# A change to a kernel

A Trainium2 kernel in Tile. Each change is traced through the code before it is run; then its result is given, and at the end why.

## The inputs

From the reference program:

~~~python
D_MODEL = 1024
BATCH = 1
SEQ = 1024
DEPTH = 2
DEC_BATCH = 8
DEC_SEQ = 16
PAST_LEN = 512
CHUNK = 64
HEAD_DIM = 64
Q_BLOCK = 128
H_A = 8
FORGET_BIAS_INIT = 3.0
H_B = 8
B_LEFT_CHUNKS = 8
B_REL_CLIP = 128
H_C = 16
HKV_C = 2
G_C = H_C // HKV_C
WINDOW = 128
C_LEFT_CHUNKS = WINDOW // CHUNK
T5_BUCKETS = 32
T5_MAX_DIST = 128
D_FF = -(-8 * D_MODEL // (3 * 256)) * 256
EPS = 1e-6
N_EVEN = (DEPTH + 1) // 2
N_ODD = DEPTH // 2
W_A = H_A * HEAD_DIM
W_B = H_B * HEAD_DIM
EVEN_IN = 3 * W_A + 3 * W_B + H_A
ODD_IN = (H_C + 2 * HKV_C) * HEAD_DIM
kernel_name = 'fox_chunkband_swa_sink_stream_step'
_drawn_inputs = setup_inputs
def setup_inputs(seed: int = 0) -> dict:
    key = jax.random.key(seed)
    ks = iter(jax.random.split(key, 32))
    def nrm(shape, scale=1.0):
        return jax.random.normal(next(ks), shape, jnp.float32) * scale
    lb = min(B_LEFT_CHUNKS * CHUNK, PAST_LEN)
    lc = min(C_LEFT_CHUNKS * CHUNK, PAST_LEN)
    return {
        'x_prompt': nrm((BATCH, SEQ, D_MODEL)),
        'x_sample': nrm((DEC_BATCH, DEC_SEQ, D_MODEL)),
        'cache_a_k': nrm((N_EVEN, DEC_BATCH, PAST_LEN, H_A, HEAD_DIM)),
        'cache_a_v': nrm((N_EVEN, DEC_BATCH, PAST_LEN, H_A, HEAD_DIM)),
        'cache_a_logf': jax.nn.log_sigmoid(FORGET_BIAS_INIT + nrm((N_EVEN, DEC_BATCH, PAST_LEN, H_A))),
        'cache_b_k': nrm((N_EVEN, DEC_BATCH, lb, H_B, HEAD_DIM)),
        'cache_b_v': nrm((N_EVEN, DEC_BATCH, lb, H_B, HEAD_DIM)),
        'cache_c_k': nrm((N_ODD, DEC_BATCH, lc, HKV_C, HEAD_DIM)),
        'cache_c_v': nrm((N_ODD, DEC_BATCH, lc, HKV_C, HEAD_DIM)),
        'norm_mix': 1.0 + nrm((DEPTH, D_MODEL), 0.05),
        'norm_ffn': 1.0 + nrm((DEPTH, D_MODEL), 0.05),
        'norm_final': 1.0 + nrm((D_MODEL,), 0.05),
        'w_in_even': nrm((N_EVEN, D_MODEL, EVEN_IN), D_MODEL ** -0.5),
        'b_forget': FORGET_BIAS_INIT + nrm((N_EVEN, H_A), 0.5),
        'rel_bias_b': nrm((N_EVEN, 2 * B_REL_CLIP + 1, H_B), 0.1),
        'w_out_even': nrm((N_EVEN, W_A + W_B, D_MODEL), (W_A + W_B) ** -0.5),
        'w_in_odd': nrm((N_ODD, D_MODEL, ODD_IN), D_MODEL ** -0.5),
        'sinks_c': nrm((N_ODD, H_C), 0.5),
        'w_out_odd': nrm((N_ODD, H_C * HEAD_DIM, D_MODEL), (H_C * HEAD_DIM) ** -0.5),
        't5_bias': nrm((T5_BUCKETS, H_C), 0.1),
        'w_ffn_in': nrm((DEPTH, D_MODEL, 2 * D_FF), D_MODEL ** -0.5),
        'w_ffn_out': nrm((DEPTH, D_FF, D_MODEL), D_FF ** -0.5),
    }
def setup_inputs(seed=0):
    import zlib
    import numpy as np
    out = dict(_drawn_inputs(seed))
    spreads = {}
    factors = {'rel_bias_b': 7.75, 'sinks_c': 8.0, 't5_bias': 5.037}
    for name, (base, spread) in spreads.items():
        noise = np.random.default_rng([zlib.crc32(name.encode()), seed]).standard_normal(out[name].shape)
        drawn = base * np.exp(spread * noise) if base else spread * noise
        out[name] = __import__('jax').numpy.asarray(drawn.astype(out[name].dtype))
    for name, factor in factors.items():
        out[name] = (out[name] * factor).astype(out[name].dtype)
    return out
~~~

## The kernel

This version passes the check below. Parts that the changes do not touch are left out, as marked.

~~~python
from contextlib import ExitStack
import numpy as np
import concourse.bacc as bacc
import concourse.bass as bass
import concourse.tile as tile
from concourse import bass_utils, mybir
from concourse._compat import with_exitstack
from concourse.masks import make_identity
F32 = mybir.dt.float32
F32R = mybir.dt.float32r
BF16 = mybir.dt.bfloat16
AF = mybir.ActivationFunctionType
# ... lines 13 to 15 left out
P = 128
D = 1024
KT = D // P
NP = 1024
NS = 128
T = NP + NS
CHUNKS = [(0, 384), (384, 768), (768, T)]
FIRST = [(0, 128), (128, 384), (384, 768), (768, T)]
HALF = T // 2
QW = HALF // 2
HD = 64
FF = 2816
NF = FF // P
PAST = 512
SK = PAST + 16
CK = 128 + 16
VW = 264
# ... lines 33 to 49 left out
def model(ctx: ExitStack, tc: tile.TileContext, I, O):
    nc = tc.nc
    V, A, G, S, E = nc.vector, nc.scalar, nc.gpsimd, nc.sync, nc.tensor
    cons = ctx.enter_context(tc.tile_pool(name="cons", bufs=1))
    dr = ctx.enter_context(tc.tile_pool(name="dr", bufs=1, space=DRAM))
    def sb(name, side="left"):
# ... lines 56 to 58 left out
    wp = ctx.enter_context(sb("w"))
# ... lines 60 to 76 left out
    qs = {k: dr.tile([8, P, NP], F32, name=f"qs_{k}") for k in "ab"}
    kh = {k: dr.tile([512, NP], F32, name=f"kh_{k}") for k in "ab"}
    kl = {k: dr.tile([512, NP], F32, name=f"kl_{k}") for k in "ab"}
    kh["c"] = dr.tile([P, NP], F32, name="kh_c")
    kl["c"] = dr.tile([P, NP], F32, name="kl_c")
    vs = {k: dr.tile([P, 8, 8, P], F32, name=f"vs_{k}") for k in "ab"}
    vs["c"] = dr.tile([P, 8, 2, P], F32, name="vs_c")
    qsm = {k: dr.tile([P, 4, NS], F32, name=f"qsm_{k}") for k in "ab"}
    ksm = {k: dr.tile([P, 4, NS], F32, name=f"ksm_{k}") for k in "ab"}
    vsm = {k: dr.tile([NS, 512], F32, name=f"vsm_{k}") for k in "ab"}
    qsm["c"] = dr.tile([16, HD, NS], F32, name="qsm_c")
    ksm["c"] = dr.tile([P, NS], F32, name="ksm_c")
    vsm["c"] = dr.tile([NS, P], F32, name="vsm_c")
    cpd = dr.tile([8, NP], F32, name="cpd")
    lsd = dr.tile([8, NS], F32, name="lsd")
    csd = dr.tile([64, SK], F32, name="csd")
    od = [dr.tile([KT, P, T], F32, name=f"od_{i}") for i in range(2)]
    xd = dr.tile([2, P, KT, HALF], F32, name="xd")
    hd = dr.tile([4, P, T], F32, name="hd")
    hds = dr.tile([NF // 2, 7, P, HALF], F32, name="hds")
    uid = [0]
    def nm(s):
        uid[0] += 1
        return f"{s}_{uid[0]}"
# ... lines 101 to 104 left out
    def load_constants():
        S.dma_start(gains, I["gains"])
        mraw = wp.tile([P, 4 * VW], F32, name="mraw", tag="wr", bufs=3)[:, :P + 16]
        S.dma_start(mraw, I["masks"])
        V.tensor_copy(maskb, mraw[:, :P])
        V.tensor_copy(mask16, mraw[:, P:])
        S.dma_start(bfg, I["bforget"])
        S.dma_start(nsink, I["sinks"])
        V.tensor_scalar(nsink, nsink, -1.0, None, ALU.mult)
    def raw_weights(src):
        n = int(np.prod(src.shape[1:]))
        raw = wp.tile([P, 4 * VW], F32, name=nm("wr"), tag="wr", bufs=3)
        S.dma_start(raw[:, :n], src)
        return raw[:, :n]
    def parts(raw, other=None, eng=G):
        op, bufs = other or (wp, 3)
        hl = op.tile([P, 2, D if other else 4 * VW], F32R, name=nm("wh"), tag="wh", bufs=bufs)
# ... lines 122 to 124 left out
    def weights(src, shape, other=None, eng=G):
        f = lambda t: t.rearrange("p (a b) -> p a b", b=shape[1])
        return tuple(f(t) for t in parts(raw_weights(src), other, eng))
    def passes(out, wts, acts, first=True, last=True, seen=False):
        n = len(wts)
        for i, ((wh_, wl_), (xh_, xl_)) in enumerate(zip(wts, acts)):
# ... lines 131 to 133 left out
    def add_square(pool, st, k, src, eng=G, tag="ta"):
# ... lines 135 to 141 left out
        if 0 < k < KT - 1:
            eng.tensor_tensor(st["acc"], st["acc"], sq, ALU.add)
# ... lines 144 to 147 left out
    def norm_rstd(pool, st):
# ... lines 149 to 151 left out
        A.activation(r0, o, AF.Sqrt, bias=eps, scale=1.0 / D)
        V.tensor_scalar(ms, o, 1.0 / D, eps, ALU.mult, ALU.add)
        V.reciprocal(r0, r0)
        V.tensor_tensor(ms, ms, r0, ALU.mult)
        V.scalar_tensor_tensor(ms, ms, -0.5, r0, ALU.mult, ALU.mult)
        st["rs"] = rs = tl("rs", "rs", 2)
        V.scalar_tensor_tensor(rs, ms, 1.5, r0, ALU.add, ALU.mult)
    def scaled(out, src, k, gi, rs):
        V.scalar_tensor_tensor(out, src, gains[:, gi, k:k + 1], rs, ALU.mult, ALU.mult)
# ... lines 161 to 178 left out
    def chunk_steps(src, act, get, finish, pieces, w=None):
        st = {"w": w} if w else {}
        def part(ci, g):
# ... lines 182 to 191 left out
            if g == pieces - 1:
                finish(st.pop(("o", ci)), c0, c1)
        return [[((c[3] - c[2]) * 10 // pieces, lambda ci=ci, g=g: part(ci, g)) for g in range(pieces)]
                for ci, c in enumerate(act)]
    def proj_q(src, act, pool, dst_heads, dst_sample, w=None):
        def finish(o, c0, c1):
            w = min(c1, NP) - c0
# ... lines 199 to 201 left out
            V.scalar_tensor_tensor(ql_[:, :w], o[:, :w], -SCALE, qh_[:, :w], ALU.mult, ALU.subtract)
            for r in range(2):
                S.dma_start(dst_heads[r][0:HD, c0:c0 + w], f32(qh_)[r * HD:(r + 1) * HD, :w])
                S.dma_start(dst_heads[r][HD:P, c0:c0 + w], f32(ql_)[r * HD:(r + 1) * HD, :w])
            if c1 > NP:
                qf = pool.tile([P, NS], F32, name=nm("qf"), tag="qf", bufs=1)
                A.activation(qf, o[:, w:w + NS], AF.Copy, scale=-SCALE)
                S.dma_start(dst_sample, qf)
        return chunk_steps(src, act, ps_any, finish, 1, w)
    def proj_qc(j, act, pool, tiles):
        def finish(o, c0, c1):
            if c0 == 0:
                tiles[j] = pool.tile([P, 2, NP], F32R, name=nm("q"), tag="q", bufs=2)
            w = min(c1, NP) - c0
            for r in range(2):
                a, b = slice(r * HD, (r + 1) * HD), slice((1 - r) * HD, (2 - r) * HD)
                hi = tiles[j][a, r, c0:c0 + w]
                A.activation(hi, o[a, :w], AF.Copy, scale=-SCALE)
                V.scalar_tensor_tensor(tiles[j][b, r, c0:c0 + w], o[a, :w], -SCALE, hi, ALU.mult, ALU.subtract)
            if c1 > NP:
                qf = pool.tile([P, NS], F32, name=nm("qf"), tag="qf", bufs=1)
                A.activation(qf, o[:, w:w + NS], AF.Copy, scale=-SCALE)
                S.dma_start(qsm["c"][2 * j:2 * j + 2], qf)
        return [s_ for l in chunk_steps(I["w_qc"][j], act, lambda: ps("m"), finish, 4) for s_ in l]
    def proj_k(src, act, pool, out, dst_hi, dst_lo, dst_sample):
        def finish(o, c0, c1):
            w = min(c1, NP) - c0
# ... lines 229 to 231 left out
            kh_ = pool.tile([P, c1 - c0], F32R, name=nm("khs"), tag="sth", bufs=2)
            kl_ = pool.tile([P, c1 - c0], F32R, name=nm("kls"), tag="stl", bufs=2)
            A.copy(kh_[:, :w], o[:, :w])
            V.tensor_tensor(kl_[:, :w], o[:, :w], kh_[:, :w], ALU.subtract)
            S.dma_start(dst_hi[:, c0:c0 + w], f32(kh_)[:, :w])
            S.dma_start(dst_lo[:, c0:c0 + w], f32(kl_)[:, :w])
            if c1 > NP:
                S.dma_start(dst_sample, kf[:, w:w + NS])
        return chunk_steps(src, act, ps_any, finish, 1)
    def proj_v(srcs, width, act, pool, nh, dst_out, dst_hl, dst_sample, gate=None):
# ... lines 242 to 244 left out
        nv = nh * HD
        for tt in range(T // P):
# ... lines 247 to 258 left out
            if gate is not None:
                V.tensor_tensor(gate[:, tt * 8:(tt + 1) * 8], o[:, 256:264], bfg, ALU.add)
            if tt < NP // P:
                vt = pool.tile([P, 4, P], F32R, name=nm("vt"), tag="vt", bufs=2)
                ov = o[:, :nv].rearrange("p (h d) -> p h d", d=HD)
                A.copy(vt[:, :nh, 0:HD], ov)
                V.tensor_tensor(vt[:, :nh, HD:P], ov, vt[:, :nh, 0:HD], ALU.subtract)
                S.dma_start(dst_hl(tt), f32(vt)[:, :nh, :])
            else:
                S.dma_start(dst_sample, vf[:, :nv])
    def proj_vt(src, act, pool, out, dst_hl, dst_sample):
        full = pool.tile([P, T], F32, name="vtf")
        done = [0]
        def finish(o, c0, c1):
# ... lines 273 to 275 left out
            while (done[0] + 1) * P <= c1:
# ... lines 277 to 280 left out
                if tt < NP // P:
                    vt = pool.tile([P, 2, P], F32R, name=nm("vt"), tag="vt", bufs=2)
                    ov = pt[:, c].rearrange("p (h d) -> p h d", d=HD)
                    A.copy(vt[:, :, 0:HD], ov)
                    V.tensor_tensor(vt[:, :, HD:P], ov, vt[:, :, 0:HD], ALU.subtract)
                    S.dma_start(dst_hl[:, tt], f32(vt))
                else:
                    vn = pool.tile([P, P], F32, name=nm("vn"), tag="vn", bufs=1)
                    A.copy(vn, pt[:, c])
                    S.dma_start(dst_sample, vn)
        return chunk_steps(src, act, ps_any, finish, 1)
    def softmax(pool, t, segs, n, mins):
        for i, (sp, c0, c1, bias) in enumerate(segs):
            init = mins[:, i - 1:i] if i else BIG
            V.tensor_tensor_reduce(t[:, c0:c1], sp, bias, 1.0, init, ALU.add, ALU.min, mins[:, i:i + 1])
        m = mins[:, len(segs) - 1:len(segs)]
        den = mins[:, 2:3]
        A.activation(t[:, :n], t[:, :n], AF.Exp, bias=m, scale=-1.0, accum_out=den)
        rd = mins[:, 3:4]
        V.reciprocal(rd, den)
        return rd
    def attn_load(pool, kind, h):
        q = pool.tile([P, NP], F32R, name=nm("q"), tag="q", bufs=2)
        kh_ = pool.tile([P, NP], F32R, name=nm("kh"), tag="kh", bufs=2)
        kl_ = pool.tile([P, NP], F32R, name=nm("kl"), tag="kl", bufs=2)
        v = pool.tile([P, 8, P], F32R, name=nm("v"), tag="v", bufs=2)
        S.dma_start(f32(q), qs[kind][h])
        for r in range(2):
            S.dma_start(f32(kh_)[r * HD:(r + 1) * HD], kh[kind][h * HD:(h + 1) * HD])
            S.dma_start(f32(kl_)[r * HD:(r + 1) * HD], kl[kind][h * HD:(h + 1) * HD])
        S.dma_start(f32(v), vs[kind][:, :, h, :])
        bt = pool.tile([P, NP], F32, name=nm("bt"), tag="bt", bufs=2)
        if kind == "a":
            S.dma_start(bt, cpd[h:h + 1, :].broadcast_to([P, NP]))
        else:
# ... lines 316 to 323 stand in the diff
            bias = pool.tile([P, NP], F32, name=nm("bq"), tag="bq", bufs=2)
            G.tensor_tensor(bias[:, :n], bt[:, :n], cqp[:, tq, h:h + 1].to_broadcast([P, n]),
# ... lines 326 to 332 stand in the diff
        for c0, c1 in split(n):
            sp = ps("s")
            w = c1 - c0
            k0 = kb0 * P + c0
            E.matmul(sp[:, :w], qt, kh_[:, k0:k0 + w], start=True, stop=False)
            dg = kind == "a" and c1 == n
            E.matmul(sp[:, :w], qt, kl_[:, k0:k0 + w], start=False, stop=not dg)
            if dg:
                E.matmul(sp[:, w - P:w], identb, maskb, start=False, stop=True)
            segs.append((sp[:, :w], c0, c1, bias[:, c0:c1]))
        un[tq] = kb0, t, softmax(pool, t, segs, n, mins)
    def transpose_step(pool, i, j, un):
        te, to = 2 * i, 2 * i + 1
        pt = ps("t")
        ph = pool.tile([P, 2, 256], F32R, name=nm("ph"), tag="ph", bufs=4)
        pl = pool.tile([P, 2, 256], F32R, name=nm("pl"), tag="pl", bufs=4)
        cols = []
        for jj in range(2):
            kb = un["b0"] + j + jj
            for s_, tq in ((0, to), (1, te)):
                kb0, tl, _ = un[tq]
                col = jj * 256 + s_ * P
                if kb0 <= kb <= tq:
                    cols.append(col)
                    E.transpose(pt[:, col:col + P], tl[:, (kb - kb0) * P:(kb - kb0 + 1) * P], ident)
                else:
                    for z in (ph, pl):
                        G.memset(f32(z)[:, jj, s_ * P:(s_ + 1) * P], 0.0)
        lo_, hi_ = cols[0], cols[-1] + P
        fh = ph.rearrange("p a b -> p (a b)")[:, lo_:hi_]
        fl = pl.rearrange("p a b -> p (a b)")[:, lo_:hi_]
# ... lines 364 to 371 stand in the diff
        ph, pl = un.pop(("p", j))
        for jj in range(2):
            vb = v[:, un["b0"] + j + jj, :]
            E.matmul(op[:, :256], vb, ph[:, jj, :], start=j + jj == 0, stop=False)
# ... lines 376 to 393 stand in the diff
        while any(p < len(l) for p, l in zip(pos, lists)):
            i = min((i for i, l in enumerate(lists) if pos[i] < len(l)),
                    key=lambda i: (done[i] + lists[i][pos[i]][0] / 2) / tot[i])
            out.append(lists[i][pos[i]])
            done[i] += out[-1][0]
            pos[i] += 1
        return out
    def run(steps):
# ... lines 402 to 419 stand in the diff
                    ts = [(4 * 109, lambda i=i, j=j, un=un: transpose_step(late["p"], i, j, un))
                          for j in range(0, nb, 2)]
                    vs_ = [(4 * 109, lambda kind=kind, h=h, i=i, j=j, nb=nb, un=un:
                            value_step(late["p"], kind, h, i, j, nb, un)) for j in range(0, nb, 2)]
                    ap.append((ts, vs_))
        vals = [z for _, v in ap for z in v]
        seq, n = [], 0
        for ts, _ in ap:
            seq.append([])
            for z in ts:
                seq[-1].append(z)
                if n > 1:
# ... lines 432 to 464 stand in the diff
                G.tensor_tensor(bias, bias, cqs[:, b:b + 1].to_broadcast([P, SK]), ALU.subtract)
                G.tensor_tensor(bias[:, PAST:], bias[:, PAST:], mask16, ALU.add)
# ... lines 467 to 472 stand in the diff
            for p in range(4):
                E.matmul(sp[p * 32:(p + 1) * 32], qbd[b % 2][:, p], un["kt"][:, p, c0:c1], start=True, stop=True)
            un["s"].append((sp, c0, c1, un["bias"][:, c0:c1]))
            if c == 1:
                un["t"] = t = pool.tile([P, SK], F32, name=nm("st"), tag="st", bufs=2)
                mins = pool.tile([P, 4], F32, name=nm("smins"), tag="mins", bufs=6)
                un["rd"] = softmax(pool, t, un["s"], SK, mins)
        def trans(un):
            un["p"] = pts = pool.tile([P, 5, P], F32, name=nm("spt"), tag="spt", bufs=1)
            pt = ps("t")
            for kb in range(4):
                E.transpose(pt[:, kb * P:(kb + 1) * P], un["t"][:, kb * P:(kb + 1) * P], ident)
            A.copy(pts[:, 0:4, :].rearrange("p a b -> p (a b)"), pt)
            un["o"] = pt = ps("o")
            E.transpose(pt[:16, 256:384], un["t"][:, PAST:SK], ident)
            A.copy(pts[:16, 4, :], pt[:16, 256:384])
        def values(un):
            op, pts = un["o"], un["p"]
            for kb in range(5):
                for p in range(4):
                    c = slice(p * 32, (p + 1) * 32)
                    lhs = pts[:, kb, c] if kb < 4 else pts[:16, 4, c]
                    rhs = un["vt"][:, kb, p * P:(p + 1) * P] if kb < 4 else un["vn"][:, p * P:(p + 1) * P]
                    E.matmul(op[c, :P], lhs, rhs, start=kb == 0, stop=kb == 4, skip_group_check=True)
            un["of"] = of = pool.tile([P, P], F32, name=nm("sof"), tag="sof", bufs=1)
            A.activation(of, op[:, :P], AF.Copy, scale=un["rd"])
        def turn(ki, b, un):
            if b == 0:
                st["o"] = pool.tile([P, 4, NS], F32, name=nm("osamp"), tag="osamp")
            osamp, op = st["o"], un["o"][:, P:2 * P]
            E.transpose(op, un["of"], ident)
            for r in range(2):
                src = op[r * HD:(r + 1) * HD].rearrange("p (a r t) -> p a r t", r=2, t=16)[:, :, r]
# ... lines 506 to 525 stand in the diff
        V.tensor_tensor_reduce(t[:, :n], sp, bias, 1.0, sk, ALU.add, ALU.min, m[:, 0:1])
        G.tensor_copy(t[:, n:n + 1], sk)
        A.activation(t[:, :n + 1], t[:, :n + 1], AF.Exp, bias=m[:, 0:1], scale=-1.0, accum_out=m[:, 1:2])
        V.reciprocal(m[:, 2:3], m[:, 1:2])
        if eng is A:
            A.activation(t[:, :n], t[:, :n], AF.Copy, scale=m[:, 2:3])
        elif eng is G:
            G.tensor_tensor(t[:, :n], t[:, :n], m[:, 2:3].to_broadcast([P, n]), ALU.mult)
        else:
            V.tensor_scalar(t[:, :n], t[:, :n], m[:, 2:3], None, ALU.mult)
        return t
    def c_scores(pool, j, t_, q, kh_, kl_, bt):
        nb = 1 if t_ == 0 else 2
        n = nb * P
        k0 = (t_ + 1 - nb) * P
        sp = ps("s")
        for r in range(2):
            qt = q[:, r, t_ * P:(t_ + 1) * P]
            so = sp[:, r * 256:r * 256 + n]
            E.matmul(so, qt, kh_[:, k0:k0 + n], start=r == 0, stop=False, skip_group_check=True)
            E.matmul(so, qt, kl_[:, k0:k0 + n], start=False, stop=True, skip_group_check=True)
        return [c_soft(pool, sp[:, r * 256:r * 256 + n], bt[:, r, 256 - n:], n,
# ... lines 548 to 561 left out
    def c_values(pool, j, t_, un):
# ... lines 563 to 569 left out
        tmp = pool.tile([HD, 256], F32, name=nm("ot"), tag="ot", bufs=1)
        if t_ % 2 == 0:
            pair["ob"] = pool.tile([HD, 2, 256], F32, name=nm("ob"), tag="ob", bufs=2)
        ob = pair["ob"]
        A.copy(tmp, op[HD:P, :256])
        split_r = lambda z: z.rearrange("p (r t) -> p r t", r=2)
        V.tensor_tensor(ob[:, :, t_ % 2 * P:(t_ % 2 + 1) * P], split_r(op[0:HD, :256]), split_r(tmp), ALU.add)
        if t_ % 2:
            for r in range(2):
                S.dma_start(od[1][j, r * HD:(r + 1) * HD, (t_ - 1) * P:(t_ + 1) * P], ob[:, r])
    def c_steps(pool, qt):
        sc, ap = [], []
        ld = {}
        def load(j):
            kv = j // 4
            if j % 4 == 0:
                kh_ = pool.tile([P, NP], F32R, name=nm("kh"), tag="kh", bufs=1)
                kl_ = pool.tile([P, NP], F32R, name=nm("kl"), tag="kl", bufs=1)
                v = pool.tile([P, 8, P], F32R, name=nm("v"), tag="v", bufs=1)
                for r in range(2):
                    S.dma_start(f32(kh_)[r * HD:(r + 1) * HD], kh["c"][kv * HD:(kv + 1) * HD])
                    S.dma_start(f32(kl_)[r * HD:(r + 1) * HD], kl["c"][kv * HD:(kv + 1) * HD])
                S.dma_start(f32(v), vs["c"][:, :, kv, :])
                ld["kv", kv] = kh_, kl_, v
            bt = pool.tile([P, 2, 256], F32, name=nm("bt"), tag="bt", bufs=2)
            S.dma_start(bt, I["bias_c"][2 * j:2 * j + 2].rearrange("r p k -> p r k"))
            G.tensor_scalar(bt, bt, -1.0, 1.0, ALU.mult, ALU.mult)
            ld[j] = qt[j], bt
        def scores(j, t_, un):
            q, bt = ld[j]
            kh_, kl_, un["v"] = ld["kv", j // 4]
            un["t"] = c_scores(pool, j, t_, q, kh_, kl_, bt)
        for j in range(8):
            for t_ in range(8):
                un = {}
                nb = 1 if t_ == 0 else 2
                s_ = [(0, lambda j=j: load(j))] if t_ == 0 else []
                sc.append(s_ + [(nb * 214, lambda j=j, t_=t_, un=un: scores(j, t_, un))])
                ap.append([(nb * 218, lambda t_=t_, un=un: c_transpose(pool, t_, un)),
                           (nb * 218, lambda j=j, t_=t_, un=un: c_values(pool, j, t_, un))])
        out = [sc[0], sc[1]]
        for u in range(len(ap)):
            out.append(sc[u + 2] if u + 2 < len(ap) else [])
            out.append(ap[u][:1])
            if u:
                out.append(ap[u - 1][1:])
        out.append(ap[-1][1:])
        return out
    def c_sample_steps(pool):
        def ld(shape, src, name):
# ... lines 620 to 622 left out
        st = {}
        def head():
            st["q"] = qa = pool.tile([P, 8, NS], F32, name="qa_c")
            for kv in range(2):
                S.dma_start(qa[kv * HD:(kv + 1) * HD], qsm["c"][kv * 8:(kv + 1) * 8].rearrange("g d t -> d g t"))
            st["b"] = bs = ld([P, 2, CK], I["bias_cs"], "bs_c")
            G.tensor_scalar(bs, bs, -1.0, 1.0, ALU.mult, ALU.mult)
            st["s"] = sk = ld([P, 2], I["sinks_s"], "sk_c")
            V.tensor_scalar(sk, sk, -1.0, None, ALU.mult)
            st["o"] = pool.tile([P, 8, NS], F32, name="osamp_c")
        def load(b, un):
            cols = slice(b * 16, (b + 1) * 16)
            un["kt"] = kt = pool.tile([P, CK], F32, name=nm("kt_c"), tag="kt_c", bufs=2)
            un["vt"] = vt = pool.tile([P, P], F32, name=nm("vt_c"), tag="vt_c", bufs=2)
            un["vn"] = vn = pool.tile([16, P], F32, name=nm("vn_c"), tag="vn_c", bufs=2)
            S.dma_start(kt[:, :P], I["cache_c_kt"][b])
            S.dma_start(kt[:, P:], ksm["c"][:, cols])
            S.dma_start(vt, I["cache_c_v"][b])
            S.dma_start(vn, vsm["c"][cols, :])
        def scores(b, kv, un):
            rows = slice(kv * HD, (kv + 1) * HD)
            qb = pool.tile([P, P], F32, name=nm("qb"), tag="qb", bufs=2)
            G.tensor_copy(qb[rows].rearrange("p (g t) -> p g t", t=16),
                          st["q"][rows, :, b * 16:(b + 1) * 16])
            sp = ps("s")
            E.matmul(sp[:, :CK], qb[rows], un["kt"][rows], start=True, stop=True)
            un["t", kv] = c_soft(pool, sp[:, :CK], st["b"][:, kv], CK, st["s"][:, kv:kv + 1], A, 4)
        def values(b, kv, un):
            rows = slice(kv * HD, (kv + 1) * HD)
# ... lines 652 to 659 left out
            E.matmul(op[rows, :P], un["vt"][:, rows], pts[:, 0], start=True, stop=False)
            E.matmul(op[rows, :P], un["vn"][:, rows], pts[:16, 1], start=False, stop=True)
            A.copy(st["o"][rows, :, b * 16:(b + 1) * 16], op[rows, :P].rearrange("p (g t) -> p g t", t=16))
        def tail():
            for kv in range(2):
                for r in range(2):
                    S.dma_start(od[1][kv * 4:(kv + 1) * 4, r * HD:(r + 1) * HD, NP:].rearrange("k d t -> d k t"),
                                st["o"][kv * HD:(kv + 1) * HD, r::2, :])
        sc, ap = [], []
        for b in range(8):
            un = {}
            sc.append([(0, lambda b=b, un=un: load(b, un))] +
                      [(250, lambda b=b, kv=kv, un=un: scores(b, kv, un)) for kv in range(2)])
            ap.append([(650, lambda b=b, kv=kv, un=un: values(b, kv, un)) for kv in range(2)])
        out = [(0, head)] + sc[0]
        for b in range(8):
            out += (sc[b + 1] if b < 7 else []) + ap[b]
# ... lines 677 to 688 left out
    def out_load(pool, o_scr, q, at):
        hl = [[page(at + 2 * p + i) for i in range(2)] for p in range(2)]
# ... lines 691 to 695 left out
    def out_proj(w_src, acts, pool, wpool, sums):
        seq = list(range(KT))
        ring = seq[KEEP:]
        for q in range(3):
            ring = ring[1:] + ring[:1]
            seq += ring[:3] + list(range(KEEP)) + ring[3:]
        have, todo = {}, [(n, seq[n]) for n in range(KT)] + [(KT * q + 3, seq[KT * q + 7]) for q in range(1, 4)]
        def step(n):
            i, j = n // KT, seq[n]
            q = QS[i]
            while todo and todo[0][0] <= n + (2 if n < KT else 0):
                j_ = todo.pop(0)[1]
# ... lines 708 to 713 left out
            V.tensor_tensor(xq(q, j), xq(q, j), o[:, :QW], ALU.add)
# ... lines 715 to 721 left out
    def b_second(pool, gi, st, b, q, k, names):
# ... lines 723 to 739 left out
        if "t4" in names:
            hi, lo = part("b21")
            G.tensor_tensor(t2, hi, t2, ALU.subtract)
            V.tensor_tensor(t2, t2, lo, ALU.add)
            split2(*part("t4"), t2, G)
    class GateUp:
# ... lines 746 to 754 left out
        def load(self, i):
            f, g = self.pairs[i]
            st = self.sts[i] = {}
            src = I["w_ffn_in"][self.layer]
            st["raw"] = ra, _ = [raw_weights(src[f + j, g]) for j in range(2)]
            hi, lo = parts(ra, None, V if i == 0 else V if i == 1 else G)
            st["a11"], st["a12"] = (hi, lo, 0), (hi, lo, 512)
        def sums(self, i, part):
# ... lines 763 to 765 left out
            if part == 0:
                sa = None if i == 0 else x_tile(1, 0, (D,))
                s1, s2 = (a21, a11) if i == 0 else (sa[:, :512], sa[:, 512:])
                V.tensor_tensor(s1, a21, a22, ALU.add)
# ... lines 770 to 772 left out
                else:
                    hl = wp.tile([P, 2, 4 * VW], F32R, name=nm("wh"), tag="wh", bufs=3)
# ... lines 775 to 786 left out
        def last_sum(self, i):
            st = self.sts[i]
            a22 = st.pop("raw")[1][:, 512:]
# ... lines 790 to 802 left out
        def keep(self, i, n, fn, qs=(0, 1)):
            f, g = self.pairs[i]
            fo, half = {"c11": (0, 0), "c12": (0, 1), "c21": (1, 0), "c22": (1, 1)}[n]
            for q in qs:
                if not g:
                    place, at = {"c11": (2, 0), "c12": (2, 2), "c22": (3 if i else 2, 0), "c21": (3, 2)}[n]
                    if i == 0 and n == "c11":
                        t = self.pool.tile([P, QW], F32, name=nm("sg"), tag="ta", bufs=3)
                    else:
                        if self.kept.get(place, (None,))[0] != i:
                            self.kept[place] = i, x_tile(1, place, (4, QW))
                        t = self.kept[place][1][:, at + q]
                    self.sts[i][n, q] = t
                    A.activation(t, fn(q, t), AF.Silu)
                elif f // 2 in PLAIN:
                    t = self.pool.tile([P, QW], F32, name=nm("hd"), tag="ta", bufs=3)
                    V.tensor_tensor(t, fn(q, t), self.sts[i - 1][n, q], ALU.mult)
                    c0 = half * HALF + q * QW
                    A.dma_start(hd[2 * PLAIN.index(f // 2) + fo, :, c0:c0 + QW], t)
                else:
                    tag, bufs = {"c11": ("acc", 2), "c22": ("tb", 2), "c21": ("rs", 2),
                                 "c12": ("ta", 3)}[n]
                    t = self.pool.tile([P, QW], F32, name=nm("hd"), tag=tag, bufs=bufs)
                    V.tensor_tensor(t, fn(q, t), self.sts[i - 1][n, q], ALU.mult)
                    self.hidden(i, n, q, t)
        def hidden(self, i, n, q, t):
# ... lines 829 to 835 left out
            c11, c21, c22 = (hs.pop(("h" + z, q)) for z in ("c11", "c21", "c22"))
# ... lines 837 to 854 left out
        def back(self, i, qs=(0, 1)):
            st = self.sts[i]
            def plus(n):
                for q in qs:
                    st[n, q] = self.pool.tile([P, QW], F32, name=nm(n), tag="tw", bufs=4)
                    V.tensor_tensor(st[n, q], st["p1", q], st["x", q][:, :QW], ALU.add)
            def added(a, bank):
                def fn(q, t):
                    V.tensor_tensor(t, st[a, q], st[bank, q][:, :QW], ALU.add)
# ... lines 864 to 874 left out
            def four():
# ... lines 876 to 879 left out
                if self.pairs[i][1]:
                    self.sts.pop(i - 1)
                    self.sts.pop(i)
            return [(5880, one), (2940, two), (0, three), (5880, four)]
        def rest(self):
            n = len(self.pairs)
            for i in range(n):
                if i > 1:
                    run(self.front(i))
                if i + 2 < n:
                    self.load(i + 2)
# ... lines 891 to 902 left out
    def down(layer, name, last):
        wb = ExitStack()
        pb = wb.enter_context(sb(name + "wb"))
        src = I["w_ffn_out"][layer]
# ... lines 907 to 912 left out
        def prep(f, ops, eng):
            w = weights(src[2 * PLAIN[f // 2] + f % 2], (KT, P), None, eng)
            raw = staged(hd[f], (T,))
            hi, lo = (page(f % 2 + n, (T,)) for n in (0, 2))
            split2(hi, lo, raw, eng)
            ops.append((w, (hi, lo)))
        def step(ops, q, j, hook=None):
# ... lines 920 to 923 left out
            V.tensor_tensor(xq(q, j), xq(q, j), o[:, :QW], ALU.add)
# ... lines 925 to 931 left out
        def prep_a(st, n, k):
# ... lines 933 to 937 left out
            if n == "t1":
                G.tensor_tensor(z, a21, a22, ALU.add)
# ... lines 940 to 947 left out
            if i == 0:
                ap[1:] = [wp.tile([P, 2, 4 * VW], F32R, name=nm("wh"), tag="wh", bufs=3)]
            if i < 2:
                hi, lo = (ap[1][:, z, 512 * i:512 * (i + 1)] for z in range(2))
            else:
                t = wp.tile([P, 4 * VW], F32R, name=nm("wr"), tag="wr", bufs=3)
# ... lines 954 to 963 left out
        def product(st, n, j, q):
# ... lines 965 to 971 left out
            for z in {"b11": (x11, u), "t1": (x12, x22), "t2": (u,), "t3": (x21, x22), "t4": (x21,),
# ... lines 973 to 975 left out
                else:
                    V.tensor_tensor(z, z, o, ALU.add)
        def combine(j, q):
            for z in (xq(2 + q, j), xq(q, j + 4), xq(2 + q, j + 4)):
                G.tensor_tensor(z, z, us[q][:, j], ALU.add)
# ... lines 981 to 984 left out
        for i, g in enumerate(GROUPS):
            st = {"pairs": g, "first": i == 0}
            for n in ORDER:
                l = [(1, lambda st=st, r=r: group_load(st, r)) for r in range(2)] if n == ORDER[0] else []
                for k in range(len(g)):
                    l.append((1, lambda st=st, n=n, k=k: prep_b(st, n, k)))
                    l.append((1, lambda st=st, n=n, k=k: prep_a(st, n, k)))
                preps.append(l)
# ... lines 993 to 997 left out
                work.append(w)
        preps.append([(1, lambda f=f: prep(f, finals, V)) for f in (2, 3)])
        run(merge([(1, lambda q=q, j=j: step(firsts, q, j)) for q in range(4) for j in range(KT)], preps[0]))
        for w, l in zip(work, preps[1:]):
# ... lines 1002 to 1007 left out
    def block_tail(li, o_scr, w_src, last, beside=None):
# ... lines 1009 to 1011 left out
        tmp, ws = ExitStack(), ExitStack()
        pages[:] = [pgs[i].enter_context(sb(f"{name}g{i}", "right")) for i in range(2)]
        pt = tmp.enter_context(sb(name + "t"))
        b, sums, acts, loads = {}, [{} for _ in range(4)], [], []
        def load(q):
            l, a = out_load(pt, o_scr, QS[q], 4 * q)
            acts.append(a)
            return l
# ... lines 1020 to 1037 left out
        run(load(0))
        with sb(name + "s", "right") as pool:
            other = beside(pool) if beside else []
            run(merge(steps[0], load(1) + load(2), other[:len(other) // 2]))
# ... lines 1042 to 1045 left out
        pages.append(pgs[2].enter_context(sb(name + "g2", "right")))
        run(steps[2][:1])
        add_up(sums[2])
        run(merge(steps[2][1:], load(3)))
# ... lines 1050 to 1055 left out
        gu.load(0)
        first_norm(1)
        second_norm(0, {"t3": (-4, -3), "b22": (-2, -1)}, ("t3", "b22"))
        gu.load(1)
        ws.close()
        pages.append(pgs[3].enter_context(sb(name + "g3", "right")))
# ... lines 1062 to 1069 left out
        second_norm(1, {n: (12 + i + 2 * (i > 3), 13 + i + 2 * (i > 3)) for i, n in zip(range(0, 10, 2), TS)})
# ... lines 1071 to 1073 left out
        tmp.close()
# ... lines 1075 to 1094 left out
    def unit(ki, p, pool, w=None):
        kind = "ab"[ki]
        if p < 4:
            return proj_q(I["w_q"][ki * 4 + p], act, pool, [qs[kind][2 * p], qs[kind][2 * p + 1]],
                          qsm[kind][:, p, :], w)
        p -= 4
        return proj_k(I["w_k"][ki * 4 + p], act, pool, O[f"{kind}_kt"][p * P:(p + 1) * P],
                      kh[kind][p * P:(p + 1) * P], kl[kind][p * P:(p + 1) * P], ksm[kind][:, p, :])
    flat = lambda ls: [s_ for l in ls for s_ in l]
    def in_proj(ki, pool, units):
        kind = "ab"[ki]
        for p in units:
            if p < 8:
                run(flat(unit(ki, p, pool)))
# ... lines 1109 to 1111 left out
            src = [I["w_vg"][j] if first else I["w_v"][ki * 2 + u, j] for j in range(2)]
            proj_v(src, VW if first else 256, act, pool, 4, O[f"{kind}_v"][:, u * 256:(u + 1) * 256],
                   lambda tt: vs[kind][:, tt, u * 4:(u + 1) * 4, :],
                   vsm[kind][:, u * 256:(u + 1) * 256], gate if first else None)
    gate = pin.tile([P, 72], F32, name="gate")
    with sb("px0", "right") as px:
        table(AF.Sqrt)
        first, pre, post = [], [], []
        for ci, (c0, c1) in enumerate(FIRST):
            xc = px.tile([P, KT, c1 - c0], F32, name=nm("xc"), tag=f"xc{ci}", bufs=1)
            for k in range(0, KT, 2):
                S.dma_start(xc[:, k:k + 2], I["x"][:, k:k + 2, c0:c1])
            if ci == 0:
                load_constants()
            for p in ((0,), (1, 2), (), ())[ci]:
                first.append(unit(0, p, pin, weights(I["w_q"][p], (KT, P), None, G)))
# ... lines 1128 to 1136 left out
            if ci < 1:
                pre.append([(1, lambda k=k, square=square: square(k)) for k in range(KT)] + one_norm[1:2])
            else:
                pre.append([(1, lambda k=k, st=st, xc=xc: add_square(px, st, k, xc[:, k], V, "sq")) for k in range(KT)]
                           + one_norm[:2])
            post.append(one_norm[2:])
# ... lines 1143 to 1148 left out
    forget(nc, pin, nm, ps, gate, ident, ones, I, O, cpd, lsd, csd, cqp, cqs)
# ... lines 1150 to 1167 left out
    with sb("samp", "right") as pa:
        nbs = pa.tile([P, SK], F32, name="nbs")
        S.dma_start(nbs, I["bias_bs"])
        G.tensor_scalar(nbs, nbs, -1.0, 1.0, ALU.mult, ALU.mult)
# ... lines 1172 to 1175 left out
        ld = x_load(lambda h, i: I["x"][:, 2 * i:2 * i + 2, h * HALF:(h + 1) * HALF])
        run(merge(flat(pr[2:]), sample_steps(pa, qbd, nbs), ld))
# ... lines 1178 to 1185 left out
    block_tail(0, od[0], I["w_out"][0], last0)
    with sb("pin1", "right") as pin:
        first = [proj_k(I["w_kc"], act, pin, O["c_kt"], kh["c"], kl["c"], ksm["c"]),
                 proj_vt(I["w_vc"], act, pin, O["c_vt"], vs["c"], vsm["c"])]
# ... lines 1190 to 1211 left out
    block_tail(1, od[1], I["w_out"][1], last1, c_sample_steps)
    xst.close()
def forget(nc, pool, nm, ps, z, ident, ones, I, O, cpd, lsd, csd, cqp, cqs):
    V, A, S, E = nc.vector, nc.scalar, nc.sync, nc.tensor
    tl = lambda s: pool.tile([P, 72], F32, name=s)
    nz, na, e, w, lw, rw, lf = (tl(s) for s in ("nz", "na", "ez", "wz", "lw", "rw", "lf"))
    V.tensor_scalar(nz, z, -1.0, None, ALU.mult)
    V.tensor_tensor(na, z, nz, ALU.min)
    A.activation(e, na, AF.Exp)
    V.tensor_scalar(w, e, 1.0, None, ALU.add)
    A.activation(lw, w, AF.Ln)
    V.reciprocal(rw, w)
    V.tensor_scalar(w, w, -1.0, None, ALU.add)
    V.tensor_tensor(w, e, w, ALU.subtract)
    V.tensor_tensor(w, w, rw, ALU.mult)
    V.tensor_tensor(lw, lw, w, ALU.add)
# ... lines 1228 to 1236 left out
    ct = pool.tile([8, NP], F32, name="ct")
    V.tensor_tensor_scan(ct, ones[:8, 0:1].to_broadcast([8, NP]), lt[:, :NP], 0.0, ALU.mult, ALU.add)
    S.dma_start(cpd, ct)
    S.dma_start(lsd, lt[:, NP:])
# ... lines 1241 to 1244 left out
    ls = pool.tile([64, SK], F32, name="ls")
    cs = pool.tile([64, SK], F32, name="cs")
    S.dma_start(ls[:, :PAST], I["cache_logf"])
    for b in range(8):
        S.dma_start(ls[b * 8:(b + 1) * 8, PAST:], lsd[:, b * 16:(b + 1) * 16])
    V.tensor_tensor_scan(cs, ones[:64, 0:1].to_broadcast([64, SK]), ls, 0.0, ALU.mult, ALU.add)
    S.dma_start(csd, cs)
    for h in range(8):
        src = csd[0:1, :]
        src = bass.AP(src.tensor, src.offset + h * SK + PAST, [[1, 16], [8 * SK, 8]])
# ... lines 1255 to 1259 left out
def layout(inp):
# ... lines 1261 to 1263 left out
    x = np.concatenate([f("x_prompt")[0], f("x_sample").reshape(NS, D)], 0)
# ... lines 1265 to 1274 left out
    def tiles(w):
# ... lines 1276 to 1282 left out
    a["w_q"] = tiles(np.concatenate([qa, qb], 1))
    a["w_k"] = tiles(np.concatenate([ka, kb], 1))
# ... lines 1285 to 1321 left out
def kernel(**inputs):
    nc = bacc.Bacc("TRN2", target_bir_lowering=False, num_devices=1)
    arrays = layout(inputs)
    I = {k: nc.dram_tensor(k, v.shape, F32, kind="ExternalInput").ap() for k, v in arrays.items()}
# ... lines 1326 to 1340 left out
~~~

## The check

Each version is built for the chip and then run in the instruction-level simulator with its race detector on. The run must end, and the outputs must be finite and agree with the reference within bounds. A version can fail by a data race, a semaphore race, a deadlock, NaN or inf, wrong values, a read of memory that it has not written, or a refusal by the build. The simulator fills memory that was never written with NaN and refuses most reads of bytes that still belong to an earlier tile. Tile gives a tile its slot at its first write; tiles of one tag take their slots in the order in which the code first writes them, while other ready work may be reordered; a deadlock over slots is found when the kernel is built.

## Change 1, to the kernel above

~~~diff
--- before.py
+++ after.py
@@ -316,8 +316,9 @@
             S.dma_start(bt[:, :640], I["bias_b"][h])
             G.tensor_scalar(bt[:, :640], bt[:, :640], -1.0, 1.0, ALU.mult, ALU.mult)
         return q, kh_, kl_, v, bt
+    tiles = [0]
     def score_step(pool, kind, h, tq, un):
-        q, kh_, kl_, v, bt = un["ins"]
+        q, kh_, kl_, v, bt = un["hd"]["ins"]
         kb0 = 0 if kind == "a" else max(0, tq - 4)
         n = (tq + 1 - kb0) * P
         if kind == "a":
@@ -326,7 +327,9 @@
                             ALU.subtract)
         else:
             bias = bt[:, 640 - n:640]
-        t = pool.tile([P, NP], F32, name=nm("t"), tag="t", bufs=6)
+        tiles[0] += 1
+        t = (wp.tile([P, 4 * VW], F32, name=nm("t"), tag="wr", bufs=3) if tiles[0] > 4 and tiles[0] % 2 else
+             pool.tile([P, NP], F32, name=nm("t"), tag="t", bufs=4))[:, :NP]
         mins = pool.tile([P, 4], F32, name=nm("mins"), tag="mins", bufs=8)
         segs = []
         qt = q[:, tq * P:(tq + 1) * P]
@@ -364,8 +367,9 @@
         A.copy(fh, pt[:, lo_:hi_])
         V.tensor_tensor(fl, pt[:, lo_:hi_], fh, ALU.subtract)
         un["p", j] = ph, pl
+    stores = []
     def value_step(pool, kind, h, i, j, nb, un):
-        v = un["ins"][3]
+        v = un["hd"]["ins"][3]
         if j == 0:
             un["o"] = ps("m")
         op = un["o"]
@@ -376,18 +380,25 @@
             E.matmul(op[:, :256], vb, pl[:, jj, :], start=False, stop=j + jj == nb - 1)
         if j + 2 < nb:
             return
+        while stores:
+            stores.pop()()
         te, to = 2 * i, 2 * i + 1
         for c, tq in ((256, to), (384, te)):
             E.matmul(op[HD:P, c:c + P], un[tq][2].to_broadcast([P, HD]), ident, start=True, stop=True,
                      skip_group_check=True)
         tmp = pool.tile([HD, 512], F32, name=nm("ot"), tag="ot", bufs=2)
-        ob = pool.tile([HD, 256], F32, name=nm("ob"), tag="ob", bufs=2)
+        if i % 2 == 0:
+            un["hd"]["ob"] = pool.tile([HD, 512], F32, name=nm("ob"), tag="ob", bufs=2)
+        ob = un["hd"]["ob"]
         A.copy(tmp, op[HD:P, :])
-        V.tensor_tensor(ob, op[0:HD, :256], tmp[:, :256], ALU.add)
-        G.tensor_tensor(ob, ob, tmp[:, 256:], ALU.mult)
+        dst = ob[:, i % 2 * 256:(i % 2 + 1) * 256].rearrange("p (s t) -> p s t", s=2)
+        V.tensor_tensor(tmp[:, :256], op[0:HD, :256], tmp[:, :256], ALU.add)
+        for s_ in range(2):
+            G.tensor_tensor(dst[:, s_], tmp[:, (1 - s_) * P:(2 - s_) * P], tmp[:, (3 - s_) * P:(4 - s_) * P], ALU.mult)
+        if i % 2 == 0:
+            return
         dst = od[0][(0 if kind == "a" else 4) + h // 2, (h % 2) * HD:(h % 2 + 1) * HD]
-        S.dma_start(dst[:, to * P:(to + 1) * P], ob[:, 0:P])
-        S.dma_start(dst[:, te * P:(te + 1) * P], ob[:, P:256])
+        stores.append(lambda: S.dma_start(dst[:, (i - 1) * 256:(i + 1) * 256], ob))
     def merge(*lists):
         tot = [max(sum(c for c, _ in l), 1) for l in lists]
         pos, done, out = [0] * len(lists), [0.0] * len(lists), []
@@ -402,18 +413,18 @@
         for _, f in steps:
             f()
     def prompt_steps(pool, late, kinds="ab"):
-        sc, ap = [], []
+        sc0, sc, ap = [], [], []
         for kind in kinds:
             for h in range(8):
                 hd = {}
                 for i in range(4):
-                    un = {"b0": 0 if kind == "a" else max(0, 2 * i - 4)}
+                    un = {"b0": 0 if kind == "a" else max(0, 2 * i - 4), "hd": hd}
                     nb = 2 * i + 2 - un["b0"]
-                    def load(kind=kind, h=h, un=un, hd=hd):
-                        if not hd:
-                            hd["ins"] = attn_load(pool, kind, h)
-                        un["ins"] = hd["ins"]
-                    sc.append([(0, load)] + [
+                    def load(kind=kind, h=h, hd=hd):
+                        hd["ins"] = attn_load(pool, kind, h)
+                    if i == 0:
+                        (sc[-1] if sc else sc0).insert(0, (0, load))
+                    sc.append([
                         (min(tq + 1, 5 if kind == "b" else 8) * 107,
                          lambda kind=kind, h=h, tq=tq, un=un: score_step(pool, kind, h, tq, un))
                         for tq in (2 * i, 2 * i + 1)])
@@ -432,33 +443,28 @@
                     seq[-1].append(vals[n - 2])
                 n += 1
         seq[-1] += vals[-2:]
-        out = [sc[0] + sc[1]]
+        out = [sc0 + sc[0] + sc[1]]
         for u in range(len(ap)):
             out.append(merge(sc[u + 2] if u + 2 < len(ap) else [], seq[u]))
         return out
     def sample_steps(pool, qbd, nbs):
         st = {}
-        def head(ki, kind):
-            st["q"] = pool.tile([P, 4, NS], F32, name=nm("qall"), tag="qall")
-            st["k"] = pool.tile([P, 4, NS], F32, name=nm("kall"), tag="kall")
-            S.dma_start(st["q"], qsm[kind])
-            S.dma_start(st["k"], ksm[kind])
+        def head(kind, hd):
+            for z, src in (("q", qsm), ("k", ksm)):
+                hd[z] = pool.tile([P, 4, NS], F32, name=nm(z + "all"), tag=z + "all")
+                S.dma_start(hd[z], src[kind])
         def load(kind, b, un):
             cols = slice(b * 16, (b + 1) * 16)
-            place = [(pool, n, 1) if b % 2 else (wp, "wh", 3) for n in ("skt", "svt")]
-            un["kt"], un["vt"] = kt, vt = [
-                p_.tile([P, 8 * VW], F32, name=nm(n), tag=n, bufs=z)[:, :4 * w].rearrange("p (a b) -> p a b", b=w)
-                for (p_, n, z), w in zip(place, (SK, 512))]
-            un["vn"] = vn = pool.tile([16, 512], F32, name=nm("svn"), tag="svn", bufs=1)
+            un["kt"] = kt = pool.tile([P, 4, SK], F32, name=nm("skt"), tag="skt", bufs=2)
+            un["vt"] = wp.tile([P, 8 * VW], F32, name=nm("svt"), tag="wh", bufs=3)[:, :2048].rearrange(
+                "p (a b) -> p a b", b=512)
             S.dma_start(kt[:, :, :PAST], I[f"cache_{kind}_kt"][b])
-            G.tensor_copy(kt[:, :, PAST:], st["k"][:, :, cols])
-            S.dma_start(vt, I[f"cache_{kind}_v"][b])
-            S.dma_start(vn, vsm[kind][cols, :])
+            G.tensor_copy(kt[:, :, PAST:], un["h"]["k"][:, :, cols])
             for r in range(2):
                 G.tensor_copy(qbd[b % 2][r * HD:(r + 1) * HD, :, r * 16:(r + 1) * 16],
-                              st["q"][r * HD:(r + 1) * HD, :, cols])
+                              un["h"]["q"][r * HD:(r + 1) * HD, :, cols])
             if kind == "a":
-                un["bias"] = bias = pool.tile([P, SK], F32, name=nm("sbi"), tag="sbi", bufs=1)
+                un["bias"] = bias = pool.tile([P, SK], F32, name=nm("sbi"), tag="sbi", bufs=2)
                 src = csd[b * 8:(b + 1) * 8, :]
                 src = bass.AP(src.tensor, src.offset, [[SK, 8], [0, 16], [1, SK]])
                 S.dma_start(bias, src)
@@ -467,6 +473,10 @@
             else:
                 un["bias"] = nbs
             un["s"] = []
+        def load_v(kind, b, un):
+            un["vn"] = vn = pool.tile([16, 512], F32, name=nm("svn"), tag="svn", bufs=2)
+            S.dma_start(un["vt"], I[f"cache_{kind}_v"][b])
+            S.dma_start(vn, vsm[kind][b * 16:(b + 1) * 16, :])
         def scores(kind, b, c, un):
             c0, c1 = ((0, 264), (264, SK))[c]
             sp = ps("s")[:, :c1 - c0]
@@ -506,20 +516,23 @@
                 A.copy(osamp[r * HD:(r + 1) * HD, :, b * 16:(b + 1) * 16], src)
             if b == 7:
                 S.dma_start(od[0][ki * 4:(ki + 1) * 4, :, NP:].rearrange("k p t -> p k t"), osamp)
-        sc, ap = [], []
+        ld, lv, sc, ap = [], [], [], []
         for ki, kind in enumerate("ab"):
+            hd = {}
             for b in range(8):
-                un = {}
-                l = [(0, lambda ki=ki, kind=kind: head(ki, kind))] if b == 0 else []
-                l.append((0, lambda kind=kind, b=b, un=un: load(kind, b, un)))
-                l += [(530, lambda kind=kind, b=b, c=c, un=un: scores(kind, b, c, un)) for c in range(2)]
-                sc.append(l)
+                un = {"h": hd}
+                l = [(0, lambda kind=kind, hd=hd: head(kind, hd))] if b == 0 else []
+                ld.append(l + [(0, lambda kind=kind, b=b, un=un: load(kind, b, un))])
+                lv.append((0, lambda kind=kind, b=b, un=un: load_v(kind, b, un)))
+                sc.append([(530, lambda kind=kind, b=b, c=c, un=un: scores(kind, b, c, un)) for c in range(2)])
                 ap.append([(545, lambda un=un: trans(un)), (1700, lambda un=un: values(un)),
                            (107, lambda ki=ki, b=b, un=un: turn(ki, b, un))])
-        out = [sc[0]]
+        at = lambda z, u: z[u] if u < len(z) else []
+        out = ld[0] + lv[:1] + sc[0] + ld[1]
         for u in range(len(ap)):
-            out += [sc[u + 1] if u + 1 < len(ap) else [], ap[u]]
-        return [s_ for l in out for s_ in l]
+            l = at(sc, u + 1)
+            out += l[:1] + lv[u + 1:u + 2] + l[1:] + ap[u][:1] + at(ld, u + 2) + ap[u][1:]
+        return out
     def c_soft(pool, sp, bias, n, sk, eng, bufs):
         t = pool.tile([P, 257], F32, name=nm("t"), tag="t", bufs=bufs)
         m = pool.tile([P, 4], F32, name=nm("mins"), tag="mins", bufs=6)
~~~

### Trace

1. Hunks in order.
 - `score_step`: inputs now come from `un["hd"]["ins"]`. A counter `tiles` sends odd tiles after the fourth to `wp` tag "wr" (bufs 3); the rest go to tag "t", now bufs 4.
 - `value_step`: a new list `stores`, `ob` widened to [64, 512] and shared by two units, a rewritten add and multiply, and one deferred DMA in place of two immediate ones.
 - `prompt_steps`: the load moves one unit earlier, and `sc0` is new.
 - `sample_steps`: `hd` per kind, "skt", "svn" and "sbi" with 2 slots, every "svt" in `wp` tag "wh", a separate `load_v`, and a new interleave.

2. Slots for `t`. Tiles 1 to 4 take tag "t", 5 takes "wr", 6 "t", 7 "wr", 8 "t". Can tile 6 start? Tiles 1 to 4 hold all four slots, so it needs tile 1 or 2 released by the transposes of unit 0. In `merge(sc[2], seq[0])` for kind a the costs are 535 and 642 against one transpose of 436. The keys are 0.23 for tile 5, then 0.5 for the transpose against 0.73 for tile 6, so the transpose is written first. Nothing in `transpose_step` for unit 0 needs tile 6. In the middle, units u, u+1 and u+2 hold three "wr" and three "t" tiles, against 3 and 4 slots.

3. Can other "wr" users close a ring with these? `raw_weights` is DMA followed by a split into "wh". It is short-lived, and the split does not need a later score tile. A raw tile between t7 and t9 makes t9 wait for t5 or for the raw; t5 is freed by the transposes of its own unit, which do not read t9. No cycle appears in the printed lines. The projection calls placed beside the prompt steps, and `x_load`, are left out. The shape [P, 4 * VW] is 1056 columns, and `[:, :NP]` takes 1024.

4. Load order. For the first head `sc` is empty, so `sc0` gets the load and `out = [sc0 + sc[0] + sc[1]]` runs it first. For head 1, `(sc[-1] if sc else sc0).insert(0, (0, load))` puts it at the front of `sc[3]`, before `sc[4]` reads `un["hd"]["ins"]`. `load` binds `hd=hd`. Tags "q", "kh", "kl", "v" and "bt" have two slots. Head 2's load sits in `sc[7]`, merged with `seq[5]`; head 0's last values (unit 3) are placed only two value steps behind the transposes, so head 0 is finished by then. The names resolve before the first read.

5. `value_step` arithmetic. PSUM columns 0:128 hold `to`, 128:256 `te`, 256:384 the factor for `to`, and 384:512 that for `te`. V adds one PSUM operand and SBUF `tmp` into `tmp[:, :256]` at equal positions. G then reads only SBUF, so the PSUM page's ban on GpSimd access in the Trainium skill is not met. For s_=0: `tmp[:, 128:256]` times `tmp[:, 384:512]`, both `te`. For s_=1: `tmp[:, 0:128]` times `tmp[:, 256:384]`, both `to`. The order in `ob` is te then to, which matches ascending tokens. For i=1 the target is columns 0:512, for i=3 it is 512:1024; `ob` is allocated at i=0 and i=2 under the same `hd`.

6. Does each deferred store get issued? The only consumer is
 `while stores:` / `stores.pop()()`
 which comes before `stores.append(...)` in the same call and after `if j + 2 < nb: return`. First trips: i=0 of head 0 pops nothing and returns at `if i % 2 == 0`. i=1 pops nothing and appends columns 0:512. i=2 pops and issues it. i=3 finds an empty list and appends columns 512:1024. i=0 of head 1 issues that. In the middle, kind a head 7 i=3 is issued by kind b head 0 i=0, even across two `prompt_steps` calls, because `stores` lives in `model`.

7. Last trip: kind b, h=7, i=3. `b0` = 2 and nb = 6, so j=4 is the final step. It is the last of `vals`, placed by `seq[-1] += vals[-2:]`. It pops whatever is there (nothing, since i=2 already emptied the list), then appends the store of `od[0][7, 64:128, 512:1024]`. No later `value_step` exists. Could a left-out line drain the list? `stores` is introduced by this diff, and lines outside its hunks are the same as in the version before, where `value_step` stored at once and no such name appears. No added line drains it: `sample_steps` and `prompt_steps` do not name it. The lambda therefore never runs and the DMA is never built.

8. Who else writes those bytes? `od` is a DRAM tile of bufs 1 with its own name. The sample `turn` writes only `[:, :, NP:]`, columns 1024 up. Other heads write other rows or indices: kind b head 6 takes rows 0:64 of index 7. So 64 by 512 floats stay unwritten. `block_tail(0, od[0], I["w_out"][0], last0)` calls `out_load(pt, o_scr, QS[q], 4 * q)` for all quarters. Its body is partly left out, but the output projection contracts over all 1024 input features for every token, so those bytes are read. The fill there is NaN.

9. Does the build stop earlier, in `sample_steps`? `ld[0] + lv[:1] + sc[0] + ld[1]` are lists of pairs. "skt" has 2 slots: `ld[u + 2]` comes after the scores of u. "svn" for u+2 comes after `values(u)`. "svt" has at most two live in three "wh" slots. `sbi` is freed by the softmax of its own b. `head` for kind b runs in `ld[8]`, at u=6, after `ld[7]` read kind a's `q` and `k` at u=5, so the single "qall" slot can be freed. `load` sets `un["vt"]` before `load_v` writes it, and `values` follows. `qbd[b % 2]` is rewritten after the scores of b-2 and Tile orders that pair. No refusal or ring shows.

10. Space. Per partition, tag "t" falls by 8192 bytes and "ob" rises by 2048. The sample tags rise by 8448 - 8192 + 2048 + 2112 = 4416. The sum falls when both pools are live; the total cannot be formed from the printed lines.

11. Weighing. The missing last store is certain on every schedule. It causes a read of DRAM that no instruction wrote, met at the first projection's load of the later tokens. NaN is the same fault. A slot deadlock in unseen merges is only possible. The forecast is a failure by a read of never-written memory, with NaN as the nearest alternative label.

Verdict before the run: it reads memory that it has not written, or goes out of bounds (chance of passing: 4 in 100).

### Result

The version produced NaN or inf.

~~~text
NonfiniteError: od_0_108 has 18432 nan elements, 25%
~~~

## Trying a fix

Step 7 found this fault. `od_0_108` is `od[0]`; 18432 is 64 rows by `QW` = 288 columns, so 25% fits a load of [128, 2, 288], likely in `out_load`, over columns 576:864 of the unstored rows.

~~~diff
--- before.py
+++ after.py
@@ -400,4 +400,6 @@
         dst = od[0][(0 if kind == "a" else 4) + h // 2, (h % 2) * HD:(h % 2 + 1) * HD]
         stores.append(lambda: S.dma_start(dst[:, (i - 1) * 256:(i + 1) * 256], ob))
+        if h == 7 and i == 3:
+            stores.pop()()
     def merge(*lists):
         tot = [max(sum(c for c, _ in l), 1) for l in lists]
~~~

Head 7 is the last of either kind, and the loop above has emptied `stores`, so the pop issues exactly the closure just appended. The final 64 by 512 floats are then written before `block_tail`. Kind a gets its last store early as well, a wait on `ob` that the older code also had. No space or slot count changes. Wrong values further on could have been hidden by the NaN, but the traced arithmetic holds. Chance of passing: 91 in 100.

The patched version passed the check.

The run confirms that the missing store was the fault, though the patched version was not run on a chip. The patch cures it: the closure is issued right after its append. It gives up the deferral of the last store of head 7 in both kinds; when one `prompt_steps` call runs both, kind a did not need this. A drain could instead be a last step in the list that `prompt_steps` returns; a call in the body of `prompt_steps` would come too early, since that body only builds the list and no store is queued before `run` calls its steps. The `out_load` reading was a guess at left-out lines.

## Why change 1 failed

A queued store exists only once some code calls its closure, so every queued store, the last one included, must be called before the first reader of its bytes; this follows from the code, since the lambda in `stores` builds nothing until it is called. Before the change `value_step` called `S.dma_start` itself, so every head's stores were built in its own call. A chip would be harmed, since no instruction writes those bytes and the projection would use whatever DRAM held (not run).

The trace in hindsight. Steps 6 to 8 decided it, but step 11 named a never-written read first and called NaN only "the nearest alternative label"; the message reports the NaN. Step 8 relied on the left-out `out_load` body, and the message settles that the bytes are read.

Step 4 is false in "head 0 is finished by then". Head 0 of kind a has 1+2+3+4 = 10 value steps, and the last falls at n = 11, inside `seq[5]`; head 2's load, cost 0, is written before it. Its slots merely wait, and the patched version keeps that order.

Step 10 is false in "8448 - 8192 + 2048 + 2112 = 4416": the old "svt" took 8 * 264 * 4 = 8448 bytes, so the rise is 4160.

To carry over. When a change turns an immediate store into a queued one that only the next call issues, run the last call of the last loop by hand and find the line that issues what it queued before the first reader of those bytes.
